# One transformer layer: gated recurrence, self-attention, cross-attention and feed-forward

A Trainium2 kernel in Tile, and a series of changes to it. Each change is traced through the code, then its result is given.

The kernel runs one layer over 512 tokens of width 1024; matmul operands are mostly split into a float32r high part and a remainder, and `mm3` sums three products of the parts in PSUM. Generators such as `hgrn_core`, `attention` and `attention_filler` emit a stretch of instructions and yield its estimated cost, and `weave` resumes the stream that has done the smallest share of its total. Weights arrive by DMA, are split into `wh` and `wl` ahead of use and are handed out in order by `unit` and `take`. Results leave PSUM through ScalarE and VectorE into SBUF tiles that rotate through tagged slots such as `big`, `th` and `tq`, while each PSUM tag has two banks. The framework generates the semaphores, and tiles of one tag take their slots in the order of their first writes in the code.

## The inputs

The reference program's inputs, by name, type and shape:

~~~text
x: float32 [1, 512, 1024]
mem: float32 [1, 256, 1024]
pre_mix_g: float32 [1, 1024]
w_in: float32 [1, 1024, 3328]
q_norm_g: float32 [1, 64]
k_norm_g: float32 [1, 64]
hg_lb: float32 [2, 2, 512]
hg_out_norm_g: float32 [1, 128]
w_out: float32 [1, 1024, 1024]
post_mix_g: float32 [1, 1024]
pre_x_g: float32 [1, 1024]
mem_norm_g: float32 [1, 1024]
w_xq: float32 [1, 1024, 1024]
w_xkv: float32 [1, 1024, 2048]
w_xo: float32 [1, 1024, 1024]
post_x_g: float32 [1, 1024]
pre_ffn_g: float32 [1, 1024]
w_up: float32 [1, 1024, 5632]
conv_w: float32 [1, 3, 5632]
conv_b: float32 [1, 5632]
w_down: float32 [1, 2816, 1024]
post_ffn_g: float32 [1, 1024]
~~~

## The kernel

This version passes the check below. Parts that the changes do not touch are left out, as marked.

~~~python
from collections import deque
from contextlib import ExitStack
import numpy as np
import concourse.bass as bass
import concourse.tile as tile
from concourse import mybir
F32 = mybir.dt.float32
F32R = mybir.dt.float32r
BF16 = mybir.dt.bfloat16
U8 = mybir.dt.uint8
ACT = mybir.ActivationFunctionType
ALU = mybir.AluOpType
AX = mybir.AxisListType
PSUM = bass.MemoryType.PSUM
P = 128
D = 1024
T = 512
NB = T // P
KC = D // P
M = 256
MB = M // P
FF = 2816
NF = FF // P
EPS = 1e-6
UP_S = (6, 8, 10, 12, 14, 16, 18)
N_MIX, N_WHOLE = 66, 110 - 2 * len(UP_S)
N_DOWN = N_WHOLE + 4 * len(UP_S)
N_UNITS = N_DOWN + 42
NP = NF // 2
GROUPS = ((0, 4), (4, 8), (8, NP))
PRODUCTS = (("w11", "b"), ("t2", "s"), ("t1", "c"), ("w22", "o"), ("t3", "s"), ("t4", "c"), ("w21", "b"))
SUMS = (("t1", "w11", "w12"), ("t3", "w22", "w12"), ("t2", "w22", "t1"), ("t4", "w21", "t2"))
BLOCKS = ("w11", "w12", "w21", "w22")
UP_PRODUCTS = (("w11", 0), ("w22", 1), ("t2", 0), ("w21", 1), ("t3", 1), ("t1", 0), ("t4", 0))
LAY_AHEAD, LOAD_AHEAD = 3, (7, 5)
SIDES_AT = (19, 20)
LOW_FROM = {"diag": 0, "side": 512}
SEEDS_AT = frozenset(range(28, 46)) | frozenset(range(60, 66))
ADDS_AT = frozenset(range(56, 62))
NEG_GROUP = frozenset((p, 1) for p in (2, 5, 6))
AHEAD = 3
HOLD_BLOCK = 4
TURN_STEP, MEM_TURN, UP_TURN = 0, (0, 4), (0, 2)
NEG_SCALAR = frozenset(range(9, 33))
NEG_POOL = frozenset(range(33, 42))
CORE_SHARE, ATT_LEAD = 53.0, 4.0
KEY_TURNS = {1: (0, 1), 2: (2, 3)}
WARM, SPREAD_STEP = 4, 2
LEVELS = (1, 2, 4, 8, 16, 32, 64)
ASK = 3
MIX_ORDER = (0, 2, 3, 1)
TMP_BUFS = {'ta': 4, 'th': 4, 'tq': 3}
def pat(t, off, dims):
    a = t[:]
    return bass.AP(tensor=a.tensor, offset=a.offset + off, ap=[list(a.ap[0])] + [list(d) for d in dims])
class Act:
    def __init__(self, hi, lo):
        self.hi, self.lo = hi, lo
    def get(self, kc, sl):
        n = next(h for h in self.hi if h is not None).shape[1]
        return self.hi[kc // n][:, kc % n, sl], self.lo[kc // n][:, kc % n, sl]
def weave(*streams):
    live = [[g, 0.0, float(total)] for g, total in streams]
    while live:
        live.sort(key=lambda s: s[1] / s[2])
        for s in live:
            try:
                step = next(s[0])
            except StopIteration:
                live.remove(s)
                break
            if step is not None:
                s[1] += step
                break
        else:
            raise RuntimeError("no stream can go on")
def layer(tc, io, out):
    nc = tc.nc
    ctx = ExitStack()
    pool = lambda name, **k: ctx.enter_context(tc.tile_pool(name=name, **k))
    const = pool("const", bufs=1)
    ps = pool("ps", bufs=2, space=PSUM)
    sm = pool("sm", bufs=24)
# ... lines 84 to 90 left out
    def small():
        return sm.tile([P, 16], F32, name="small", tag="small")
    def bank(tag):
        return ps.tile([P, 512], F32, name="ps_" + tag, tag=tag)
    def big(shape, dt=F32):
        return b8.tile(shape, dt, name="big", tag="big")
    def tmp2(shape=(P, 512), dt=F32, tag="ta"):
        return t2.tile(list(shape), dt, name="tmp2", tag=tag, bufs=TMP_BUFS[tag])
    def tmp4(shape, dt=F32):
        return t4.tile(shape, dt, name="tmp4", tag="tmp4")
    def split(hi, lo, src, eng=None):
        nc.scalar.copy(hi, src)
        (eng or nc.vector).tensor_sub(lo, src, hi.bitcast(F32))
    def split_scaled(hi, lo, src, factor):
        nc.scalar.mul(hi, src, factor)
        nc.vector.scalar_tensor_tensor(out=lo, in0=src, scalar=factor, in1=hi.bitcast(F32), op0=ALU.mult,
                                       op1=ALU.subtract)
    def half(c):
        return slice(c * 512, c * 512 + 512)
# ... lines 110 to 112 left out
    def weight_block(name, cols):
        if name in BLOCKS:
            return io["wd"][BLOCKS.index(name)][:, cols]
        return sums[name][cols.start // 1024][:, :cols.stop - cols.start]
    def width(u):
        return slice(u * 1024, min(u * 1024 + 1024, NP * 512))
# ... lines 119 to 130 left out
    def raw_room(i):
        if i < N_DOWN:
            rooms[0] += 1
            if rooms[0] % 4 >= 2 and i >= N_MIX + 6:
                return tmp4([P, 1024])
            return rawp.tile([P, 1024], F32, name="raw", tag="raw")
        k = (i - N_DOWN) % 4
        if k < 2:
            return rawp.tile([P, 1024], F32, name="raw", tag="raw")
        if k == 2:
            spare[0] = big([P, 2, 1024])
        return spare[0][:, k - 2, :]
    def source(i):
        kind, n = plan[i]
        return io["w"][n] if kind == "w" else io["wu"][n, ("diag", "side").index(kind)]
# ... lines 146 to 160 left out
    def add_blocks(kind, raw, ahead):
        if kind == "diag":
            both = vp.tile([P, 1024], F32, name="both", tag="vv")
# ... lines 164 to 174 left out
    def issue():
# ... lines 176 to 183 left out
        wh = wp.tile([P, 1024], F32R, name="wh", tag="wh")
        wl = wp.tile([P, 1024], F32R, name="wl", tag="wl")
# ... lines 186 to 205 left out
    def plan_sums(out_name, first_name, second_name, u):
        n = width(u).stop - width(u).start
        def seed():
            t = dram.tile([P, n + 32], F32, name="sum_%s_%d" % (out_name, u), tag="sum_%s_%d" % (out_name, u))[:, :n]
            sums.setdefault(out_name, []).append(t)
            with tc.issue_after(last_load[0]):
                nc.sync.dma_start(t, weight_block(first_name, width(u)))
        seeds.append(seed)
        adds.append(lambda: nc.gpsimd.dma_start(sums[out_name][u], weight_block(second_name, width(u)),
                                                accum_op=ALU.add))
# ... lines 216 to 219 left out
    def issue_ahead():
        while issued[0] < min(hold[0], taken[0] + AHEAD):
            issue()
        while N_MIX + 4 <= taken[0] and loaded[0] < min(N_UNITS, taken[0] + LOAD_AHEAD[loaded[0] >= N_DOWN]):
            raws.append(load_w())
    def unit(n):
        taken[0] += 1
        issue_ahead()
        wh, wl = pending.popleft()
        return wh.rearrange("p (k n) -> p k n", k=n), wl.rearrange("p (k n) -> p k n", k=n)
    def take():
        taken[0] += 1
        issue_ahead()
        return pending.popleft()
    def mm3(o, a, b, start, stop, again=False):
        nc.tensor.matmul(o, a[0], b[0], start=start, stop=False, skip_group_check=again)
        nc.tensor.matmul(o, a[0], b[1], start=False, stop=False, skip_group_check=again)
        last_mm[0] = nc.tensor.matmul(o, a[1], b[0], start=False, stop=stop, skip_group_check=again).ins
    def blk(b):
        return slice(b * P, (b + 1) * P)
    def rows_bc(src, n):
        return src[None, :].to_broadcast([P, n])
    def gains(*names, eng=None):
        g = big([P, 2, D])
        for i, name in enumerate(names):
            (eng or nc.gpsimd).dma_start(g[:, i, :], rows_bc(io[name], D))
        return [g[:, i, :] for i in range(len(names))]
    def rstd_of(ss, n, width, r=None):
        r = small() if r is None else r
        nc.gpsimd.tensor_scalar(r[:, :n], ss, 1.0 / width, EPS, op0=ALU.mult, op1=ALU.add)
        last_pow[0] = nc.gpsimd.tensor_tensor(out=r[:, :n], in0=r[:, :n], in1=nhalf[:, :n], op=ALU.pow).ins
        return r
    R = 8
    def rstd_part(ss, i, last):
        nc.gpsimd.tensor_scalar(ss[:, i + 4:i + 5], ss[:, i:i + 1], 1.0 / D, ss[:, i + 3:i + 4] if i else EPS,
                                op0=ALU.mult, op1=ALU.add)
        if last:
            last_pow[0] = nc.gpsimd.tensor_tensor(out=ss[:, R:R + 1], in0=ss[:, i + 4:i + 5], in1=nhalf[:, 0:1],
                                                  op=ALU.pow).ins
    def scale_rows(xb, r, g, h, c):
        nc.vector.scalar_tensor_tensor(out=h[:, half(c)], in0=xb[:, half(c)], scalar=r, in1=g[:, half(c)],
                                       op0=ALU.mult, op1=ALU.mult)
    def turn_in(h, act, b, tags):
        for c in range(2):
            o = bank(tags[c]).rearrange("p (k n) -> p k n", k=4)
            for k in range(4):
                nc.tensor.transpose(o[:, k, :], h[:, blk(c * 4 + k)], ident)
            hi, lo = act.hi, act.lo
            if len(hi) == 2:
                split(hi[c][:, :, blk(b)], lo[c][:, :, blk(b)], o)
            else:
                split(hi[0][:, c * 4:c * 4 + 4, blk(b)], lo[0][:, c * 4:c * 4 + 4, blk(b)], o)
    def row_rstd(xb, h):
        ss = small()
        nc.scalar.activation(h, xb, ACT.Square, accum_out=ss[:, 0:1])
        return rstd_of(ss[:, 0:1], 1, D)[:, 0:1]
    def residual_part(ss, y, g, i, cols, last, tag="ta"):
        n = cols.stop - cols.start
        yg = tmp2(tag=tag)[:, :n]
        nc.scalar.activation(yg, y, ACT.Square, accum_out=ss[:, i:i + 1])
        rstd_part(ss, i, last)
        nc.vector.tensor_mul(yg, y, g[:, cols])
        return yg, cols
    def residual_add(ss, part, xb):
        yg, cols = part
        nc.vector.scalar_tensor_tensor(out=xb[:, cols], in0=yg, scalar=ss[:, R:R + 1], in1=xb[:, cols],
                                       op0=ALU.mult, op1=ALU.add)
    def between(x, g_post, g_pre, act):
        def first(b, y):
            ss = small()
            return ss, residual_part(ss, y, g_post, 0, half(0), False, "th")
# ... lines 291 to 302 left out
    def new_act():
        return Act([big([P, 4, T], F32R) for _ in range(2)], [big([P, 4, T], F32R) for _ in range(2)])
    def room_x():
        xt = [big([P, 2, D]) for _ in range(2)]
        return [xt[b // 2][:, b % 2, :] for b in range(NB)]
    def load_x():
        x = room_x()
        for b in range(NB):
            nc.sync.dma_start(x[b], io["x"][blk(b), :])
        return x
    MM = 0.216
    def proj_fm(act, n, tag, use):
        o = bank(tag)
        w = unit(8)
        for kc in range(8):
            mm3(o[:, :n], (w[0][:, kc, :], w[1][:, kc, :]), act.get(kc, slice(0, n)), kc == 0, kc == 7)
            if kc % 2 and kc < 7:
                yield 6 * MM * n / 512
        use(o)
        yield 6 * MM * n / 512
    def proj_tm(act, tags, use, n=512):
        o = [bank(t) for t in tags]
        nk = 1024 // n
        for j in range(8 // nk):
            w = unit(nk)
            for b in range(len(tags)):
                for k in range(nk):
                    kc = nk * j + k
                    mm3(o[b][:, :n], act.get(kc, blk(b)), (w[0][:, k, :], w[1][:, k, :]), kc == 0, kc == 7)
                if kc == 7:
                    use(b, o[b])
                yield 3 * nk * MM * n / 512
    y_tags = ("b", "b", "c", "c"), ("s", "s", "o", "o")
    def res_step(o, act, b, j, w, first, last):
        for k in range(2):
            mm3(o, act.get(2 * j + k, blk(b)), (w[0][:, k, :], w[1][:, k, :]), first and k == 0, last and k == 1)
    def res_first(act, order, ready):
        y0 = [bank(t) for t in y_tags[0]]
        for i, j in enumerate(order):
            while not ready(j):
                yield None
            w = unit(2)
            for b in range(NB):
                res_step(y0[b], act, b, j, w, i == 0, i == 3)
                yield 6 * MM
        return y0
    def res_second(act, order, y0, done):
        y1 = [bank(t) for t in y_tags[1]]
        hold[0] = taken[0] + 4
        ws = [unit(2) for _ in range(4)]
        got = [done[0](b, y0[b]) for b in range(NB)]
        turns = deque()
        for b in range(NB + 1):
            for i, j in enumerate(order):
                if b < NB:
                    res_step(y1[b], act, b, j, ws[i], i == 0, i == 3)
                if 1 < b < NB and i == TURN_STEP:
                    turns.popleft()()
            if b:
                turns.append(done[1](b - 1, got[b - 1], y1[b - 1]))
            if b == HOLD_BLOCK:
                hold[0] = N_UNITS
                issue_ahead()
        return turns
    def drain(g):
        for _ in g:
            pass
    ident = const.tile([P, P], F32, name="ident")
    gcol = const.tile([P, KC], F32, name="gcol")
    ones = const.tile([P, P], F32, name="ones")
    nhalf = const.tile([P, 16], F32, name="nhalf")
    mark = const.tile([P, 1], F32, name="mark")
    warm = tmp2()
    xt = [big([P, 4, T]) for _ in range(2)]
    nc.scalar.dma_start(gcol, io["gx"])
    nc.gpsimd.memset(ones, 1.0)
    nc.vector.memset(warm[:, :256], 0.0)
    nc.gpsimd.memset(nhalf, -0.5)
    nc.scalar.copy(small(), nhalf)
    def load_xt(kc, n):
        nc.sync.dma_start(xt[kc // 4][:, kc % 4:kc % 4 + n, :], io["xt"][:, kc:kc + n, :])
    raw = rawp.tile([P, 1024], F32, name="raw", tag="raw")
    for c in range(2):
        load_xt(c, 1)
        nc.sync.dma_start(raw[:, half(c)], io["w"][0][:, half(c)])
    loaded[0] = 1
    w_raw = [raw]
    load_xt(2, 2)
    w_raw.append(load_w())
    load_xt(4, 2)
    load_xt(6, 2)
    warm_ps = bank("b")
    for _ in range(WARM):
        nc.tensor.matmul(warm_ps[:, :256], ones, warm[:, :256], start=True, stop=True)
    hT = new_act()
    after = []
    def split_x(kc):
        src = xt[kc // 4][:, kc % 4, :]
        hi, lo = hT.get(kc, slice(0, T))
        cast = nc.scalar.mul(hi, src, gcol[:, kc:kc + 1]).ins
        rest = nc.vector.scalar_tensor_tensor(out=lo, in0=src, scalar=gcol[:, kc:kc + 1], in1=hi.bitcast(F32),
                                              op0=ALU.mult, op1=ALU.subtract).ins
        return cast, rest
    def split_w(wh, wl, raw):
        cast = (nc.scalar.copy if after else nc.vector.tensor_copy)(wh, raw).ins
        return cast, nc.vector.tensor_sub(wl, raw, wh.bitcast(F32)).ins
    def in_turn(make, *args):
        with ExitStack() as stack:
            for ins in after:
                stack.enter_context(tc.issue_after(ins))
            after[:] = make(*args)
    v_ps = [bank(t) for t in "soso"]
    xr = room_x()
    ws = []
    for j in range(4):
        if j >= 2:
            w_raw.append(load_w())
        wh = wp.tile([P, 1024], F32R, name="wh", tag="wh")
        wl = wp.tile([P, 1024], F32R, name="wl", tag="wl")
        for k in range(2):
            parts = [(split_x, 2 * j + k), (split_w, wh[:, half(k)], wl[:, half(k)], w_raw[j][:, half(k)])]
            for part in parts if after else parts[::-1]:
                in_turn(*part)
        for k in range(2):
            kc = 2 * j + k
            for a, w in ((0, wh), (0, wl), (1, wh)):
                for b in range(NB):
                    nc.tensor.matmul(v_ps[b], hT.get(kc, blk(b))[a], w[:, half(k)],
                                     start=kc == 0 and a == 0 and w is wh, stop=kc == 7 and a == 1)
    nc.sync.dma_start(ident, io["ident"])
    for b in range(NB):
        nc.sync.dma_start(xr[b], io["x"][blk(b), :])
    ident_r = const.tile([P, P], F32R, name="ident_r")
    nc.vector.tensor_copy(ident_r, ident)
# ... lines 437 to 439 left out
    rx = const.tile([P, 2 * NB], F32, name="rx")
    for b in range(NB):
        nc.scalar.activation(tmp4([P, D]), xr[b], ACT.Square, accum_out=rx[:, b:b + 1])
    r = rstd_of(rx[:, :NB], NB, D, rx[:, NB:])
    diag_r = tmp2((P, NB, P), tag="th")
    for b in range(NB):
        nc.vector.tensor_scalar(diag_r[:, b, :], ident, r[:, b:b + 1], None, op0=ALU.mult)
    r_bc = big([P, T])
    def spread_r():
        r_ps = bank("c")
        with tc.issue_after(last_mm[0]):
            for b in range(NB):
                nc.tensor.matmul(r_ps[:, blk(b)], ones, diag_r[:, b, :], start=True, stop=True)
        copied = nc.scalar.copy(r_bc, r_ps).ins
        hold[0] = N_UNITS
        with tc.issue_after(copied):
            issue_ahead()
        for b in range(NB):
            put_v(b, v_ps[b])
    masks = const.tile([P, len(LEVELS), P], U8, name="masks")
    masks_f = tmp4([P, len(LEVELS), P])
    lbt = const.tile([P, 2, 2, 4], F32, name="lbt")
    og = const.tile([P, 1], F32, name="og")
    cw = const.tile([P, 2 * NF, 4], F32, name="cw")
    qkg = const.tile([P, 2, 64], F32, name="qkg")
    with tc.issue_after(last_load[0]):
        nc.sync.dma_start(lbt, io["hg_lb"])
        nc.sync.dma_start(og, io["hg_out_norm_g"][:, None])
        nc.sync.dma_start(masks_f, io["masks"])
        nc.sync.dma_start(qkg[:, 0, :], rows_bc(io["q_norm_g"], 64))
        nc.sync.dma_start(qkg[:, 1, :], rows_bc(io["k_norm_g"], 64))
        nc.sync.dma_start(cw, io["conv"])
    nc.gpsimd.tensor_copy(masks, masks_f)
    lb = const.tile([P, 2, 4], F32, name="lb")
    oml = const.tile([P, 2, 4], F32, name="oml")
    lmx = const.tile([P, 2, 4], F32, name="lmx")
    nc.vector.tensor_max(lmx, lbt[:, :, 0, :], lbt[:, :, 1, :])
    nc.vector.tensor_sub(lbt, lbt, lmx[:, :, None, :].to_broadcast([P, 2, 2, 4]))
    nc.scalar.activation(lbt, lbt, ACT.Exp)
    nc.vector.tensor_add(lmx, lbt[:, :, 0, :], lbt[:, :, 1, :])
    nc.vector.reciprocal(lmx, lmx)
    nc.vector.tensor_mul(lb, lbt[:, :, 0, :], lmx)
    nc.vector.tensor_scalar(oml, lb, -1.0, 1.0, op0=ALU.mult, op1=ALU.add)
    v = big([P, NB, T])
    mix = Act([None] * 4, [None] * 4)
    def pair(act, i):
        t = big([P, 2, 2, T], F32R)
        act.hi[i], act.lo[i] = t[:, 0], t[:, 1]
    sg_box, heads, qkv, rec_done, last_gate = [], {}, {}, [0], [None]
    def put_v(b, o):
        nc.scalar.mul(v[:, b, :], o, r[:, b:b + 1])
    def scaled(put):
        def use(o):
            z = tmp2()
            nc.vector.tensor_mul(z, o, r_bc)
            put(z)
        return use
    def put_sg(b, o):
        if not sg_box:
            sg_box.append(big([P, NB, T]))
        s = tmp2()
        nc.scalar.activation(s, o, ACT.Sigmoid, scale=r[:, b:b + 1])
        nc.vector.scalar_tensor_tensor(out=sg_box[0][:, b, :], in0=o, scalar=r[:, b:b + 1], in1=s,
                                       op0=ALU.mult, op1=ALU.mult)
        sg_box.append(b)
    def hgrn_in(h, between=()):
        qk = big([P, 2, 2, T])
        tt = big([P, 2048])
        q = tmp2(tag="tq")
        def put_q(z):
            nc.scalar.activation(q, z, ACT.Sigmoid)
            nc.vector.tensor_mul(q, z, q)
        def put_f(d):
            def put(z):
                f = tt[:, d * T:(d + 1) * T]
                k = qk[:, 1, d, :]
                nc.scalar.activation(f, z, ACT.Sigmoid)
                nc.scalar.activation(k, z, ACT.Sigmoid, scale=-1.0)
                last_gate[0] = nc.scalar.activation(f, f, ACT.Identity, scale=oml[:, d, h:h + 1],
                                                    bias=lb[:, d, h:h + 1]).ins
                nc.vector.scalar_tensor_tensor(out=qk[:, 0, 1 - d, :], in0=f, scalar=oml[:, d, h:h + 1], in1=q,
                                               op0=ALU.mult, op1=ALU.mult)
            return put
        for put in (put_q, put_f(0), put_f(1)):
            yield from proj_fm(hT, T, "b", scaled(put))
            for job in between[:3]:
                job()
            between = between[3:]
        heads[h] = (q, qk, tt)
    def hgrn_core(h):
        while h not in heads:
            yield None
        q, qk, tt = heads[h]
        room = big([P, 2048])
        a = room[:, 0:1024].rearrange("p (s w n) -> p s w n", s=NB, w=2)
        kt = room[:, 1024:1536].rearrange("p (s n) -> p s n", s=NB)
        st = room[:, 1536:1792].rearrange("p (g n) -> p g n", g=2)
        diag = a[:, :, 0, :]
        ksum, kc, qc = [tmp2(tag="th") for _ in range(3)]
        nc.scalar.mul(ksum, qk[:, 1, 0, :], oml[:, 0, h:h + 1])
        nc.vector.scalar_tensor_tensor(out=ksum, in0=qk[:, 1, 1, :], scalar=oml[:, 1, h:h + 1], in1=ksum,
                                       op0=ALU.mult, op1=ALU.add)
        for side, to in ((1, kc), (0, qc)):
            (nc.vector.tensor_copy if (h, side) == (1, 0) else nc.scalar.copy)(
                to, pat(qk, side * 2 * T, [[2, T // 2], [T + 1, 2]]))
        o = bank("c").rearrange("p (b n) -> p b n", b=NB)
        for b in range(NB):
            nc.tensor.matmul(o[:, b, :], ksum[:, blk(b)], q[:, blk(b)], start=True, stop=True)
        nc.scalar.copy(diag, o)
        yield 1.0
        toff = 0
        for i, m in enumerate(LEVELS + (128, 256)):
            if m <= 64:
                if m > 1:
                    kc = tmp2(tag="th")
                    nc.scalar.copy(kc, pat(qk, 2 * T, [[2 * m, T // (2 * m)], [T + m, 2], [1, m]]))
                o = bank("c").rearrange("p (b n) -> p b n", b=NB)
                for b in range(NB):
                    nc.tensor.matmul(o[:, b, :], kc[:, blk(b)], qc[:, blk(b)] if m == 1 else
                                     pat(qk, b * P, [[2 * m, P // (2 * m)], [T + m, 2], [1, m]]),
                                     start=True, stop=True)
            elif m == 128:
                o = bank("c").rearrange("p (b n) -> p b n", b=NB)
                for sb in range(NB):
                    tb = sb ^ 1
                    nc.tensor.matmul(o[:, sb, :], qk[:, 1, sb % 2, blk(sb)], qk[:, 0, tb % 2, blk(tb)],
                                     start=True, stop=True)
            else:
                o = bank("c").rearrange("p (b n) -> p b n", b=NB)
                for sb in range(NB):
                    nc.tensor.transpose(o[:, sb, :], qk[:, 1, sb // 2, blk(sb)], ident)
                nc.scalar.copy(kt, o)
                yield 0.5
                o = bank("c")[:, :256].rearrange("p (g n) -> p g n", g=2)
                for sb in range(NB):
                    nc.tensor.matmul(o[:, sb // 2, :], kt[:, sb, :], v[:, sb, blk(h)],
                                     start=sb % 2 == 0, stop=sb % 2 == 1)
                nc.scalar.copy(st, o)
                yield 1.0
                break
            nblk = T // m
            npair = nblk // 2
            for s, off, gap in ((1, 1, nblk - 1), (0, nblk + 1, -(nblk + 1))):
                c = pat(qk, s * 2 * T, [[2 * m, npair], [T + m, 2], [1, m]])
                nc.vector.tensor_tensor(out=c, in0=c, in1=pat(tt, toff + off, [[2, npair], [gap, 2], [0, m]]),
                                        op=ALU.mult)
            if m < 128:
                src = tt[:, toff:toff + 2 * nblk].rearrange("p (i two) -> p two i", two=2)
                toff += 2 * nblk
                nc.vector.tensor_mul(tt[:, toff:toff + nblk], src[:, 0, :], src[:, 1, :])
                nc.vector.copy_predicated(diag, masks[:, i:i + 1, :].to_broadcast([P, NB, P]), o)
            else:
                nc.scalar.copy(a[:, :, 1, :], o)
            yield 1.0
        o = bank("c").rearrange("p (b n) -> p b n", b=NB)
        for tb in range(NB):
            nc.tensor.matmul(o[:, tb, :], a[:, tb, 0, :], v[:, tb, blk(h)], start=True, stop=False)
            nc.tensor.matmul(o[:, tb, :], a[:, tb ^ 1, 1, :], v[:, tb ^ 1, blk(h)], start=False, stop=False)
            nc.tensor.matmul(o[:, tb, :], qk[:, 0, tb // 2, blk(tb)], st[:, 1 - tb // 2, :], start=False, stop=True)
        on = tmp2((P, NB, P), tag="th")
        ss = small()
        for b in range(NB):
            nc.scalar.activation(on[:, b, :], o[:, b, :], ACT.Square, accum_out=ss[:, b:b + 1])
        r = rstd_of(ss[:, :NB], NB, P)
        yield 3.0
        while len(sg_box) < 1 + NB:
            yield None
        for b in range(NB):
            nc.vector.scalar_tensor_tensor(out=on[:, b, :], in0=o[:, b, :], scalar=r[:, b:b + 1],
                                           in1=sg_box[0][:, b, blk(h)], op0=ALU.mult, op1=ALU.mult)
        o = bank("c").rearrange("p (b n) -> p b n", b=NB)
        for b in range(NB):
            nc.tensor.transpose(o[:, b, :], on[:, b, :], ident)
        if h % 2 == 0:
            pair(mix, 2 + h // 2)
        split_scaled(*mix.get(4 + h, slice(0, T)), o.rearrange("p b n -> p (b n)"), og[:, 0:1])
        rec_done[0] += 1
        yield 0.5
    def rope_tables():
        rope, cs = qkv["tables"][:, 0:4], qkv["tables"][:, 4:6]
        with tc.issue_after(last_gate[0]):
            for b in range(NB):
                nc.scalar.mul(cs[:, :, b, :], cs[:, :, b, :], r[:, b:b + 1])
        nc.vector.tensor_scalar(qkg[:, 0, :], qkg[:, 0, :], 0.125, None, op0=ALU.mult)
        for i in range(2):
            nc.vector.tensor_mul(rope[:, 2 * i], cs[:, 0], qkg[:, None, i, :].to_broadcast([P, NB, 64]))
            gs = pat(qkg, i * 64 + 1, [[0, NB], [2, 32], [-1, 2]])
            nc.vector.tensor_tensor(out=rope[:, 2 * i + 1].rearrange("p b (i two) -> p b i two", two=2),
                                    in0=cs[:, 1].rearrange("p b (i two) -> p b i two", two=2), in1=gs, op=ALU.mult)
        return rope
    def norm_rope(z, nh, which, b):
        n = nh * 64
        rope = qkv["rope"]
        u = tmp2()
        nc.scalar.activation(u[:, :n], z, ACT.Square, scale=r[:, b:b + 1])
        ss = small()
        nc.vector.tensor_reduce(ss[:, :nh], u[:, :n].rearrange("p (h d) -> p h d", h=nh), axis=AX.X, op=ALU.add)
        rz = rstd_of(ss[:, :nh], nh, 64)
        xn = tmp2()
        x3 = xn[:, :n].rearrange("p (h d) -> p h d", h=nh)
        st = rope[:, 2 * which + 1, b, :]
        ss4 = st.rearrange("p (i two) -> p i two", two=2)[:, None].to_broadcast([P, nh, 32, 2])
        nc.vector.tensor_tensor(out=u[:, :n].rearrange("p (h i two) -> p h i two", h=nh, two=2),
                                in0=pat(z, 1, [[64, nh], [2, 32], [-1, 2]]), in1=ss4, op=ALU.mult)
        ct = rope[:, 2 * which, b, :][:, None, :].to_broadcast([P, nh, 64])
        nc.vector.tensor_tensor(out=x3, in0=z.rearrange("p (h d) -> p h d", h=nh), in1=ct, op=ALU.mult)
        nc.vector.tensor_add(xn[:, :n], xn[:, :n], u[:, :n])
        nc.vector.tensor_tensor(out=x3, in0=x3, in1=rz[:, :nh, None].to_broadcast([P, nh, 64]), op=ALU.mult)
        return x3
    def put_kv(b, z):
        vv = qkv["vv"]
        split_scaled(vv[:, b, :, 0, :], vv[:, b, :, 1, :], z[:, 128:256].rearrange("p (h d) -> p h d", h=2), r[:, b:b + 1])
        kr = norm_rope(z[:, 0:128], 2, 1, b)
        if "kd" not in qkv:
            qkv["kd"] = big([P, NB, 2, 2, 2, 64], F32R)
        kd = qkv["kd"][:, b]
        (nc.vector.tensor_copy if b == NB - 1 else nc.scalar.copy)(
            kd[:, :, 0], kr[:, :, None, :].to_broadcast([P, 2, 2, 64]))
        nc.vector.tensor_tensor(out=kd[:, :, 1], in0=kr[:, :, None, :].to_broadcast([P, 2, 2, 64]),
                                in1=kd[:, :, 0].bitcast(F32), op=ALU.subtract)
    def turn_k(b):
        o = bank(tm_tags[b]).rearrange("p (k n) -> p k n", k=4)
        kd4 = qkv["kd"][:, b].rearrange("p a b c d -> p (a b) (c d)")
        for i in range(4):
            nc.tensor.transpose(o[:, i, :].bitcast(F32R), kd4[:, i, :], ident_r)
        nc.scalar.copy(qkv["kT"][:, :, blk(b)], o)
    def load_tables():
        qkv["tables"] = big([P, 6, NB, 64])
        nc.scalar.dma_start(qkv["tables"][:, 4:6], io["rope"])
    def open_qkv():
        qkv["rope"] = rope_tables()
        qkv["kT"] = big([P, 4, T], F32R)
        qkv["vv"] = vp.tile([P, NB, 2, 2, 64], F32R, name="vv", tag="vv")
        qkv["qT"] = [big([P, 4, T], F32R) for _ in range(2)]
    def rope_q(b, z):
        qr = norm_rope(z, 8, 0, b)
        qs = tmp4([P, 8, 2, 64], F32R)
        split(qs[:, :, 0, :], qs[:, :, 1, :], qr)
        return qs.rearrange("p h a d -> p h (a d)")
    def turn_q(b, q3):
        for g in range(2):
            o = bank("c").rearrange("p (k n) -> p k n", k=4)
            for i in range(4):
                nc.tensor.transpose(o[:, i, :].bitcast(F32R), q3[:, 4 * g + i, :], ident_r)
            if g:
                nc.vector.tensor_copy(qkv["qT"][g][:, :, blk(b)], o)
            else:
                nc.scalar.copy(qkv["qT"][g][:, :, blk(b)], o)
    tm_tags = ("s", "s", "o", "o")
    kv = {}
    def mem_load():
        kv["g"], = gains("mem_norm_g", eng=nc.scalar)
        kv["rows"] = big([P, MB, D])
        for b in range(MB):
            nc.scalar.dma_start(kv["rows"][:, b, :], io["mem"][blk(b), :])
    def mem_norm():
        for b in range(MB):
            m = kv["rows"][:, b, :]
            r = row_rstd(m, tmp4([P, D]))
            for c in range(2):
                scale_rows(m, r, kv["g"], m, c)
    def mem_turn():
        kv["m"] = Act([big([P, 8, M], F32R)], [big([P, 8, M], F32R)])
        for b in range(MB):
            turn_in(kv["rows"][:, b, :], kv["m"], b, "so")
    def mix_projections():
        mem_load()
# ... lines 707 to 715 left out
        def rope_job(b):
            return lambda: roped.__setitem__(b, rope_q(b, zs[b]))
        def turn_job(b):
            return lambda: turn_q(b, roped[b])
        jobs = [rope_job(0), rope_job(1)]
        for b in range(NB):
# ... lines 722 to 726 left out
    def cores():
        for h in range(3):
            yield from hgrn_core(h)
# ... lines 730 to 732 left out
    weave((mix_projections(), 100.0), (cores(), CORE_SHARE))
    kT, vv, qT = qkv["kT"], qkv["vv"], qkv["qT"]
    scaled = [0]
    def softmax(s, n, width):
        s3 = s.rearrange("p (n k) -> p n k", n=n)
        mx = small()
        nc.vector.tensor_reduce(mx[:, :n], s3, axis=AX.X, op=ALU.max, negate=True)
        e = tmp2((P, n, width), tag="tq")
        for i in range(n):
            nc.scalar.activation(e[:, i, :], s3[:, i, :], ACT.Exp, bias=mx[:, i:i + 1], accum_out=mx[:, 2 + i:3 + i])
        nc.vector.reciprocal(mx[:, 4:4 + n], mx[:, 2:2 + n])
        for i in range(n):
            scaled[0] += 1
            if scaled[0] % 3:
                nc.scalar.mul(e[:, i, :], e[:, i, :], mx[:, 4 + i:5 + i])
            else:
                nc.vector.tensor_scalar(e[:, i, :], e[:, i, :], mx[:, 4 + i:5 + i], None, op0=ALU.mult)
        return e
    att_done, turned = [0], [False]
    def attention():
        probs, pts, atts = {}, {}, {}
        def scores(i):
            h, qb = divmod(i, 4)
            s = bank("s")
            for c in range(2):
                nc.tensor.matmul(s, qT[h // 4][:, h % 4, blk(qb)], kT[:, 2 * (h // 4) + c, :],
                                 start=c == 0, stop=c == 1)
            probs[i] = softmax(s, 1, 512)
        def turn(i):
            if i % 4 == 0:
                pts[i // 4] = [big([P, 4, T], F32R) for _ in range(2)]
            (hi, lo), e = pts[i // 4], probs.pop(i)
            o = bank("o").rearrange("p (k n) -> p k n", k=4)
            for c in range(4):
                nc.tensor.transpose(o[:, c, :], e[:, 0, blk(c)], ident)
            split(hi[:, :, blk(i % 4)], lo[:, :, blk(i % 4)], o)
        def weigh(h):
            pt = pts.pop(h)
            if h % 2 == 0:
                atts[h // 2] = tmp2()
            att = atts[h // 2]
            o = bank("o")
            for c in range(4):
                for j in range(2):
                    nc.tensor.matmul(o, vv[:, c, h // 4].rearrange("p a d -> p (a d)"), pt[j][:, c, :],
                                     start=c + j == 0, stop=c == 3 and j == 1)
            low, high = slice(0, 64), slice(64, 128)
            dst, oth = (low, high) if h % 2 == 0 else (high, low)
            nc.scalar.copy(att[dst, :], o[oth, :])
            nc.vector.tensor_add(att[dst, :], o[dst, :], att[dst, :])
            if h % 2:
                if h % 4 == 1:
                    pair(mix, h // 4)
                split(*mix.get(h // 2, slice(0, T)), att)
                att_done[0] += 1
        n = 8 * NB
        yield ATT_LEAD
        while not turned[0]:
            yield None
        for i in range(n + 3):
            if i < n:
                scores(i)
            if 2 <= i <= n + 1:
                turn(i - 2)
            if i % 4 == 2 and i > 4:
                weigh(i // 4 - 1)
            yield 1.1
    def put_kx(c):
        def put(o):
            split(*kv["k"].get(c, slice(0, M)), o[:, :M])
        return put
    def put_vx(c):
        t = big([P, 2, MB, T], F32R)
        kv["v", c] = Act([t[:, 0]], [t[:, 1]])
        def put(b, o):
            split(*kv["v", c].get(b, slice(0, T)), o)
        return put
    def attention_filler():
        kv["k"] = Act([None] * 2, [None] * 2)
        for c in range(8):
            if c % 4 == 0:
                t = big([P, 2, 4, M], F32R)
                kv["k"].hi[c // 4], kv["k"].lo[c // 4] = t[:, 0], t[:, 1]
            for step in proj_fm(kv["m"], M, "b", put_kx(c)):
                yield step
# ... lines 818 to 820 left out
        yield from proj_tm(kv["m"], "bb", put_vx(0))
        kv["y0"] = yield from res_first(mix, MIX_ORDER, lambda j: rec_done[0] == 4 if j >= 2 else att_done[0] >= 2 * j + 2)
    weave((hgrn_core(3), 22.0), (attention(), 46.0), (attention_filler(), 52.0))
    x = load_x()
# ... lines 825 to 833 left out
    def put_qx(c):
        def put(o):
            hi, lo = qx.get(c, slice(0, T))
            nc.scalar.mul(hi, o, 0.0625)
            nc.vector.scalar_tensor_tensor(out=lo, in0=o, scalar=0.0625, in1=hi.bitcast(F32),
                                           op0=ALU.mult, op1=ALU.subtract)
        return put
    def queries():
        for c in range(8):
            if c % 2 == 0:
                pair(qx, c // 2)
            yield from proj_fm(hT, T, "b", put_qx(c))
            asked[0] = c + 1
        kv["x0"] = yield from res_first(ox, range(4), lambda j: heads_done[0] > j)
    def cross():
        probs, pts = {}, {}
        def scores(i):
            h, g = divmod(i, 2)
            s = bank("s")
            for j in range(2):
                for c in range(2):
                    mm3(s[:, j * 256:j * 256 + 256], qx.get(2 * h + c, blk(2 * g + j)),
                        kx.get(2 * h + c, slice(0, M)), c == 0, c == 1)
            probs[i] = softmax(s, 2, 256)
        def turn(i):
            h, g = divmod(i, 2)
            if g == 0:
                pts[h] = big([P, 2, MB, T], F32R)
            pt, e = pts[h], probs.pop(i)
            o = bank("o").rearrange("p (k n) -> p k n", k=2)
            for c in range(MB):
                for j in range(2):
                    nc.tensor.transpose(o[:, c, blk(j)], e[:, j, blk(c)], ident)
            cs = slice(g * 256, g * 256 + 256)
            split(pt[:, 0, :, cs], pt[:, 1, :, cs], o)
        def weigh(h):
            pt = pts.pop(h)
            pair(ox, h)
            for c in range(2):
                o = bank("o")
                for i in range(MB):
                    mm3(o, kv["v", h // 2].get(i, blk(2 * (h % 2) + c)), (pt[:, 0, i, :], pt[:, 1, i, :]), i == 0, i == MB - 1)
                split(*ox.get(2 * h + c, slice(0, T)), o)
            heads_done[0] += 1
# ... lines 878 to 894 left out
    def group_sides(g):
        n = GROUPS[g][1] - GROUPS[g][0]
        even, odd = acts[g]
        t = big([P, 2, 4, 256])
        sides.append(t)
        nc.vector.tensor_sub(t[:, 0, :n], even[:, :n, half_t[1]], odd[:, :n, half_t[1]])
        nc.vector.tensor_sub(t[:, 1, :n], even[:, :n, half_t[0]], t[:, 0, :n])
        nc.vector.tensor_sub(even[:, :n, half_t[1]], even[:, :n, half_t[1]], even[:, :n, half_t[0]])
# ... lines 903 to 922 left out
    def lay_ahead(i):
        while len(laid) < min(len(order), i):
            laid[order[len(laid)]] = left_side(*order[len(laid)])
# ... lines 926 to 966 left out
    def full_h(k):
        nc.vector.tensor_add(fulls[k], hT.hi[k].bitcast(F32), hT.lo[k].bitcast(F32))
    def sum_of_h(k):
        o, i0, i1 = of_h[k]
        nc.vector.tensor_sub(o, i0, i1)
        split(*sums_of_h[k], o)
# ... lines 973 to 978 left out
    def next_bank():
        tag_at[0] += 1
        return bank(up_tags[(tag_at[0] - 1) % 4])
# ... lines 982 to 1027 left out
    def out_part(ss, y, i, cols, last, tag="ta"):
        n = cols.stop - cols.start
        yg = tmp2(tag=tag)[:, :n]
        nc.scalar.activation(yg, y, ACT.Square, accum_out=ss[:, i:i + 1])
        rstd_part(ss, i, last)
        g0 = cols.start % 512
        nc.vector.tensor_mul(yg, y, acts[2][cols.start // 512][:, 3, g0:g0 + n])
        return yg, cols
    lay_ahead(3)
    group_sides(2)
    def products(y, p, j, w, b):
        hi, lo = laid[p, j // 4]
        ac, wc = (slice(None), j % 4, blk(b)), half(j % 2)
        mm3(y[b], (hi[ac], lo[ac]), (w[0][:, wc], w[1][:, wc]), j == 0 and p < 6, j == NP - 1, p == 6)
    def finish(b, ss, done):
        for i, part in enumerate(done):
            residual_add(ss, part, x[b])
            (nc.sync, nc.scalar)[i % 2].dma_start(out[blk(b), part[1]], x[b][:, part[1]])
# ... lines 1046 to 1095 left out
    def tm(w, c0, order=range(4)):
        w3 = w[:, c0:c0 + 512].reshape(KC, P, 512)
        for j in order:
            units.append(w3[2 * j:2 * j + 2].transpose(1, 0, 2).reshape(P, 1024))
    def fm(w, c0):
        units.append(w[:, c0:c0 + P].reshape(KC, P, P).transpose(1, 0, 2).reshape(P, 1024))
    def head(h):
        for base in (768, 1280, 1792):
            fm(w_in, base + h * P)
# ... lines 1105 to 1130 left out
def pack_up(w_up):
    w = w_up.reshape(2, 4, P, 2, NF, P).transpose(4, 0, 3, 2, 1, 5)
    w = w.reshape(NF, 4, P, 512)[list(UP_S)]
    return w[:, [0, 3, 1, 2]].reshape(len(UP_S), 2, 2, P, 512).transpose(0, 1, 3, 2, 4).reshape(len(UP_S), 2, P, 1024)
def pack_down(w_down):
    w = w_down.reshape(NP, 2, P, 2, 512).transpose(1, 3, 2, 0, 4)
    return w.reshape(4, P, NP * 512)
# ... lines 1138 to 1149 left out
def kernel(**inputs):
# ... lines 1151 to 1169 left out
    for name, arr in arrays.items():
        arr = np.ascontiguousarray(arr)
        feed[f"in_{name}_dram"] = arr
        io[name] = nc.dram_tensor(f"in_{name}_dram", arr.shape, mybir.dt.from_np(arr.dtype), kind="ExternalInput").ap()
    out = nc.dram_tensor("out_0_dram", (T, D), F32, kind="ExternalOutput").ap()
# ... lines 1175 to 1179 left out
~~~

## The check

Each version is built for the chip and then run in the instruction-level simulator with its race detector on. The run must end, and the outputs must be finite and agree with the reference within bounds. A version can fail by a data race (a PSUM bank conflict among them), a semaphore race, a deadlock, NaN or inf, wrong values, a read of memory that it has not written, or a refusal by the build. The simulator fills memory that was never written with NaN and refuses most reads of bytes that still belong to an earlier tile. Tile gives a tile its slot at its first write; tiles of one tag take their slots in the order in which the code first writes them, while other ready work may be reordered; a deadlock over slots is found when the kernel is built.

## Change 1, to the kernel above

~~~diff
--- before.py
+++ after.py
@@ -44,6 +44,7 @@
 NEG_SCALAR = frozenset(range(9, 33))
 NEG_POOL = frozenset(range(33, 42))
 CORE_SHARE, ATT_LEAD = 53.0, 4.0
+PREP = 2.0
 KEY_TURNS = {1: (0, 1), 2: (2, 3)}
 WARM, SPREAD_STEP = 4, 2
 LEVELS = (1, 2, 4, 8, 16, 32, 64)
@@ -369,12 +370,13 @@
             pass
     ident = const.tile([P, P], F32, name="ident")
     gcol = const.tile([P, KC], F32, name="gcol")
-    ones = const.tile([P, P], F32, name="ones")
+    parity = const.tile([P, P + 2], F32R, name="parity")
     nhalf = const.tile([P, 16], F32, name="nhalf")
     mark = const.tile([P, 1], F32, name="mark")
     warm = tmp2()
     xt = [big([P, 4, T]) for _ in range(2)]
     nc.scalar.dma_start(gcol, io["gx"])
+    ones = tmp2((P, P), tag="tq")
     nc.gpsimd.memset(ones, 1.0)
     nc.vector.memset(warm[:, :256], 0.0)
     nc.gpsimd.memset(nhalf, -0.5)
@@ -395,6 +397,8 @@
     for _ in range(WARM):
         nc.tensor.matmul(warm_ps[:, :256], ones, warm[:, :256], start=True, stop=True)
     hT = new_act()
+    for i in range(2):
+        nc.gpsimd.memset(parity.rearrange("p (i two) -> p i two", two=2)[:, :, i].bitcast(F32), 1.0 - i)
     after = []
     def split_x(kc):
         src = xt[kc // 4][:, kc % 4, :]
@@ -456,8 +460,8 @@
             issue_ahead()
         for b in range(NB):
             put_v(b, v_ps[b])
-    masks = const.tile([P, len(LEVELS), P], U8, name="masks")
-    masks_f = tmp4([P, len(LEVELS), P])
+    masks = const.tile([P, len(LEVELS) - 1, P], U8, name="masks")
+    masks_f = tmp4([P, len(LEVELS) - 1, P])
     lbt = const.tile([P, 2, 2, 4], F32, name="lbt")
     og = const.tile([P, 1], F32, name="og")
     cw = const.tile([P, 2 * NF, 4], F32, name="cw")
@@ -465,7 +469,7 @@
     with tc.issue_after(last_load[0]):
         nc.sync.dma_start(lbt, io["hg_lb"])
         nc.sync.dma_start(og, io["hg_out_norm_g"][:, None])
-        nc.sync.dma_start(masks_f, io["masks"])
+        nc.sync.dma_start(masks_f, io["masks"][:, 1:, :])
         nc.sync.dma_start(qkg[:, 0, :], rows_bc(io["q_norm_g"], 64))
         nc.sync.dma_start(qkg[:, 1, :], rows_bc(io["k_norm_g"], 64))
         nc.sync.dma_start(cw, io["conv"])
@@ -535,27 +539,26 @@
         kt = room[:, 1024:1536].rearrange("p (s n) -> p s n", s=NB)
         st = room[:, 1536:1792].rearrange("p (g n) -> p g n", g=2)
         diag = a[:, :, 0, :]
-        ksum, kc, qc = [tmp2(tag="th") for _ in range(3)]
+        near = room[:, 1024:2048]
+        ksum = tmp2(tag="th")
         nc.scalar.mul(ksum, qk[:, 1, 0, :], oml[:, 0, h:h + 1])
+        nc.vector.tensor_tensor(out=pat(near, T, [[2, T // 2], [1 - T, 2]]), in0=pat(qk, 0, [[2, T // 2], [T + 1, 2]]),
+                                in1=pat(qk, 3 * T + 1, [[2, T // 2], [-(T + 1), 2]]), op=ALU.mult)
         nc.vector.scalar_tensor_tensor(out=ksum, in0=qk[:, 1, 1, :], scalar=oml[:, 1, h:h + 1], in1=ksum,
                                        op0=ALU.mult, op1=ALU.add)
-        for side, to in ((1, kc), (0, qc)):
-            (nc.vector.tensor_copy if (h, side) == (1, 0) else nc.scalar.copy)(
-                to, pat(qk, side * 2 * T, [[2, T // 2], [T + 1, 2]]))
-        o = bank("c").rearrange("p (b n) -> p b n", b=NB)
-        for b in range(NB):
-            nc.tensor.matmul(o[:, b, :], ksum[:, blk(b)], q[:, blk(b)], start=True, stop=True)
-        nc.scalar.copy(diag, o)
-        yield 1.0
+        pairs = lambda t: t.rearrange("p (i two) -> p i two", two=2)
+        nc.vector.tensor_tensor(out=pat(near, 0, [[2, T // 2], [T + 1, 2]]), in0=pairs(ksum), in1=pairs(q), op=ALU.mult)
+        sides = [[tmp2(dt=F32R, tag="th") for _ in range(2)] for _ in range(2)]
+        for i in range(2):
+            split(*sides[i], near[:, i * T:i * T + T])
         toff = 0
         for i, m in enumerate(LEVELS + (128, 256)):
-            if m <= 64:
-                if m > 1:
-                    kc = tmp2(tag="th")
-                    nc.scalar.copy(kc, pat(qk, 2 * T, [[2 * m, T // (2 * m)], [T + m, 2], [1, m]]))
+            if 1 < m <= 64:
+                kc = tmp2(tag="th")
+                nc.scalar.copy(kc, pat(qk, 2 * T, [[2 * m, T // (2 * m)], [T + m, 2], [1, m]]))
                 o = bank("c").rearrange("p (b n) -> p b n", b=NB)
                 for b in range(NB):
-                    nc.tensor.matmul(o[:, b, :], kc[:, blk(b)], qc[:, blk(b)] if m == 1 else
+                    nc.tensor.matmul(o[:, b, :], kc[:, blk(b)],
                                      pat(qk, b * P, [[2 * m, P // (2 * m)], [T + m, 2], [1, m]]),
                                      start=True, stop=True)
             elif m == 128:
@@ -564,7 +567,7 @@
                     tb = sb ^ 1
                     nc.tensor.matmul(o[:, sb, :], qk[:, 1, sb % 2, blk(sb)], qk[:, 0, tb % 2, blk(tb)],
                                      start=True, stop=True)
-            else:
+            elif m == 256:
                 o = bank("c").rearrange("p (b n) -> p b n", b=NB)
                 for sb in range(NB):
                     nc.tensor.transpose(o[:, sb, :], qk[:, 1, sb // 2, blk(sb)], ident)
@@ -587,9 +590,17 @@
                 src = tt[:, toff:toff + 2 * nblk].rearrange("p (i two) -> p two i", two=2)
                 toff += 2 * nblk
                 nc.vector.tensor_mul(tt[:, toff:toff + nblk], src[:, 0, :], src[:, 1, :])
-                nc.vector.copy_predicated(diag, masks[:, i:i + 1, :].to_broadcast([P, NB, P]), o)
+                if m > 1:
+                    nc.vector.copy_predicated(diag, masks[:, i - 1:i, :].to_broadcast([P, NB, P]), o)
             else:
                 nc.scalar.copy(a[:, :, 1, :], o)
+            if m == 1:
+                yield PREP
+                o = bank("c")
+                for n in range(2):
+                    for k in range(2):
+                        nc.tensor.matmul(o, parity[:, n:n + P], sides[n][k], start=n + k == 0, stop=n + k == 2)
+                nc.scalar.copy(diag, o.rearrange("p (b n) -> p b n", b=NB))
             yield 1.0
         o = bank("c").rearrange("p (b n) -> p b n", b=NB)
         for tb in range(NB):
~~~

The own-position and level-1 scores now come from elementwise products in `near`, summed by `parity` matmuls, while `ones` becomes a `tq` tile and `masks` loses its first level. Two things are to be checked: whether `near` and the two `parity` windows put each product at its place in `diag`, and whether the `th` and `tq` slots can hold `sides` and `ones` until their last reads.

The first product writes `near[T + 2i]` from query 2i and key 2i+1, and `near[2i + 1]` from query 2i+1 and key 2i. The second writes own positions to `near[2i]` and `near[T + 2i + 1]`. The first T columns thus belong to even keys, the next T to odd keys. `parity` holds 1.0 in even columns, so the window at 0 puts the first sums into even rows of `diag`, and the window at 1, ending at column 128 of 130, puts the second into odd rows. Places outside a pair are overwritten by levels 2 to 64, whose masks, loaded from index 1, are read at `i - 1`.

Tag `th` has four slots. `ksum` is last read by the second product, before `split` writes `sides`; the `parity` matmuls read the four `sides` at `m == 1`, and the first `kc` comes at `m == 2`.

`ones` takes one of three `tq` slots. Its last printed read is in `spread_r`, which forms the `r_bc` that `scaled` needs before `put_q` writes any `q`.

The new yield also moves `weave`. `hgrn_core(3)` reaches the `c` bank of its last transposes after 2 + 1 + 6 + 1 + 1.5 + 3 = 14.5 of 22, a share of 0.659. The filler first writes `y0[3]` at 34.992 of 52, a share of 0.673, so `y0[2]` and `y0[3]` do not take both `c` slots ahead of that bank.

Verdict: it passes the check.

Result: the version passed the check.

## Change 2, on top of change 1

~~~diff
--- before.py
+++ after.py
@@ -567,7 +567,7 @@
                     tb = sb ^ 1
                     nc.tensor.matmul(o[:, sb, :], qk[:, 1, sb % 2, blk(sb)], qk[:, 0, tb % 2, blk(tb)],
                                      start=True, stop=True)
-            elif m == 256:
+            else:
                 o = bank("c").rearrange("p (b n) -> p b n", b=NB)
                 for sb in range(NB):
                     nc.tensor.transpose(o[:, sb, :], qk[:, 1, sb // 2, blk(sb)], ident)
~~~

The branch of `hgrn_core` that builds `kt` and `st` and ends the level loop is now entered by `else` instead of `elif m == 256`. Two things are to be checked: whether every `m` other than 256 is taken by an earlier condition, and whether `diag` and `a[:, :, 1, :]` are fully written before the closing matmuls read them.

`LEVELS + (128, 256)` begins with `m == 1`. The first condition is `1 < m <= 64` and the second `m == 128`, so neither takes it. In the version it starts from, `m == 1` passed all branches by and went on to the decay, the `parity` matmuls and the copy to `diag`. Under `else` it enters the last branch at once: the keys are transposed into `kt`, `st` is formed, and `break` ends the loop on its first pass.

`room` is a new `big` tile of 2048 columns. `a` is columns 0 to 1023, with `diag` as `a[:, :, 0, :]`. Up to the break only `near`, columns 1024 to 2047, and `kt` and `st` inside it have been written. The copy to `diag` stands below the break, and `nc.scalar.copy(a[:, :, 1, :], o)` is reached only at `m == 128`.

The first closing matmul, on `a[:, tb, 0, :]` with `tb == 0`, therefore reads bytes of `room` that nothing wrote. The decays and levels 2 to 128 are lost as well, but wrong sums would show only when outputs are compared, after this read.

Verdict: it reads memory that it has not written, or goes out of bounds.

Result: the version read memory that it had not written, or went out of bounds.

~~~text
RuntimeError: Attempt to read data for sbuf tensor big_479 (id: 82) accessed memory that's uninitialized
~~~

## Change 3, on top of change 1

This one passes the check and is taken as given; a later change starts from it.

~~~diff
--- before.py
+++ after.py
@@ -44,7 +44,7 @@
 NEG_SCALAR = frozenset(range(9, 33))
 NEG_POOL = frozenset(range(33, 42))
 CORE_SHARE, ATT_LEAD = 53.0, 4.0
-PREP = 2.0
+PREP = 1.5
 KEY_TURNS = {1: (0, 1), 2: (2, 3)}
 WARM, SPREAD_STEP = 4, 2
 LEVELS = (1, 2, 4, 8, 16, 32, 64)
@@ -378,6 +378,8 @@
     nc.scalar.dma_start(gcol, io["gx"])
     ones = tmp2((P, P), tag="tq")
     nc.gpsimd.memset(ones, 1.0)
+    for i in range(2):
+        nc.gpsimd.memset(parity.rearrange("p (i two) -> p i two", two=2)[:, :, i].bitcast(F32), 1.0 - i)
     nc.vector.memset(warm[:, :256], 0.0)
     nc.gpsimd.memset(nhalf, -0.5)
     nc.scalar.copy(small(), nhalf)
@@ -397,8 +399,6 @@
     for _ in range(WARM):
         nc.tensor.matmul(warm_ps[:, :256], ones, warm[:, :256], start=True, stop=True)
     hT = new_act()
-    for i in range(2):
-        nc.gpsimd.memset(parity.rearrange("p (i two) -> p i two", two=2)[:, :, i].bitcast(F32), 1.0 - i)
     after = []
     def split_x(kc):
         src = xt[kc // 4][:, kc % 4, :]
@@ -548,9 +548,15 @@
                                        op0=ALU.mult, op1=ALU.add)
         pairs = lambda t: t.rearrange("p (i two) -> p i two", two=2)
         nc.vector.tensor_tensor(out=pat(near, 0, [[2, T // 2], [T + 1, 2]]), in0=pairs(ksum), in1=pairs(q), op=ALU.mult)
-        sides = [[tmp2(dt=F32R, tag="th") for _ in range(2)] for _ in range(2)]
+        hi, lo = [tmp4([P, 2, T], F32R) for _ in range(2)]
+        split(hi, lo, near.rearrange("p (a t) -> p a t", a=2))
+        yield PREP
+        o = bank("c")
         for i in range(2):
-            split(*sides[i], near[:, i * T:i * T + T])
+            for part in (hi, lo):
+                nc.tensor.matmul(o, parity[:, i:i + P], part[:, i], start=i == 0 and part is hi, stop=i == 1 and part is lo)
+        nc.scalar.copy(diag, o.rearrange("p (b n) -> p b n", b=NB))
+        yield 1.0
         toff = 0
         for i, m in enumerate(LEVELS + (128, 256)):
             if 1 < m <= 64:
@@ -594,14 +600,8 @@
                     nc.vector.copy_predicated(diag, masks[:, i - 1:i, :].to_broadcast([P, NB, P]), o)
             else:
                 nc.scalar.copy(a[:, :, 1, :], o)
-            if m == 1:
-                yield PREP
-                o = bank("c")
-                for n in range(2):
-                    for k in range(2):
-                        nc.tensor.matmul(o, parity[:, n:n + P], sides[n][k], start=n + k == 0, stop=n + k == 2)
-                nc.scalar.copy(diag, o.rearrange("p (b n) -> p b n", b=NB))
-            yield 1.0
+            if m > 1:
+                yield 1.0
         o = bank("c").rearrange("p (b n) -> p b n", b=NB)
         for tb in range(NB):
             nc.tensor.matmul(o[:, tb, :], a[:, tb, 0, :], v[:, tb, blk(h)], start=True, stop=False)
~~~

## Change 4, on top of change 1

~~~diff
--- before.py
+++ after.py
@@ -44,7 +44,7 @@
 NEG_SCALAR = frozenset(range(9, 33))
 NEG_POOL = frozenset(range(33, 42))
 CORE_SHARE, ATT_LEAD = 53.0, 4.0
-PREP = 2.0
+PREP = 2.4
 KEY_TURNS = {1: (0, 1), 2: (2, 3)}
 WARM, SPREAD_STEP = 4, 2
 LEVELS = (1, 2, 4, 8, 16, 32, 64)
~~~

The progress that `hgrn_core` reports before its `parity` matmuls, `PREP`, rises from 2.0 to 2.4, which shifts how `weave` interleaves the streams. Two things are to be checked: whether the new order of first writes lets every shared slot, such as those of `c` and `big`, be released by earlier work, and whether `weave` always has a stream able to go on.

`weave` resumes the stream with the smallest share done. The filler's key projections yield 8 × 2.592 and its value projection 10.368, together 31.104; `res_first` then starts `y0[0]` to `y0[3]`, 1.296 apart. `weigh(3)` comes at 23.8/46 = 0.517, so `ready(0)` holds by then. `y0[2]` and `y0[3]`, both of tag `c`, are first written at 33.696/52 = 0.648 and 34.992/52 = 0.673. `hgrn_core(3)` resumes its last stretch, which transposes `on`, after 2.4 + 1 + 6 + 1 + 1.5 + 3 = 14.9, a share of 0.677. With 2.0 it stood at 0.659, ahead of `y0[3]`.

Tag `c` has two slots, and `y0[2]` and `y0[3]` now take both before the bank for those transposes. They keep them until all four `j` are added. `j == 3` reads `mix.get(7, ...)`, which `split_scaled` fills from that third bank. The bank waits for `y0`, and `y0` waits for the bank. No `big` tile enters this, since `h == 3` opens no pair.

`weave` itself goes on: if the filler yields `None` for want of `rec_done[0] == 4`, the core can step. The circle closes over slots.

Verdict: it deadlocks.

Result: the version deadlocked.

~~~text
DeadlockException: Deadlock detected!
Tile ps_c_2890 (needed by I-2891, InstMatmult from kernel.py::623) is waiting for a slot of tag 'c' of pool 'ps' (bufs=2); all of that tag's slots are held by ps_c_2789, ps_c_2790.
Tile raw_3407 (needed by I-3408, InstDMACopy from kernel.py::160) is waiting for a slot of tag 'raw' (without tag= or offset=, a tile's tag is its name) of pool 'rawp' (bufs=2); all of that tag's slots are held by raw_3395, raw_3401.
Tile wh_3397 (needed by I-3399, InstTensorCopy from kernel.py::190) is waiting for a slot of tag 'wh' (without tag= or offset=, a tile's tag is its name) of pool 'wp' (bufs=4); all of that tag's slots are held by wh_2732, wh_2793, wh_3132, wh_3181.
If the tiles on a line above must be live at the same time, raise bufs= for their tag or give some of them another tag.
[cut]
~~~

## Change 5, on top of change 3

~~~diff
--- before.py
+++ after.py
@@ -573,7 +573,7 @@
                     tb = sb ^ 1
                     nc.tensor.matmul(o[:, sb, :], qk[:, 1, sb % 2, blk(sb)], qk[:, 0, tb % 2, blk(tb)],
                                      start=True, stop=True)
-            elif m == 256:
+            else:
                 o = bank("c").rearrange("p (b n) -> p b n", b=NB)
                 for sb in range(NB):
                     nc.tensor.transpose(o[:, sb, :], qk[:, 1, sb // 2, blk(sb)], ident)
~~~

In `hgrn_core`, the branch that transposes keys into `kt`, forms `st` and breaks out of the level loop now stands under `else` rather than `elif m == 256`. Two things are to be checked: whether the pass with `m == 1` still reaches its decay update and continues to later levels, and whether `a[:, :, 1, :]` is written before the final matmuls read it.

`m` first takes the value 1. `1 < m <= 64` and `m == 128` both refuse it, so `else` takes it: the keys go through a `c` bank into `kt`, `st` is formed, and `break` leaves the loop. The decay update of `c` and the product into `tt` stand below the break, so the pass with `m == 1` never reaches them and no later level is entered.

`diag`, which is `a[:, :, 0, :]`, was filled before the loop from the `parity` matmuls, so the first closing matmul finds its operand written. `a[:, :, 1, :]` has one writer, `nc.scalar.copy(a[:, :, 1, :], o)`, reached only when `m` is 128. `room` is a new `big` tile, and `near`, `kt` and `st` lie in its columns from 1024 on.

At `tb == 0` the second closing matmul reads `a[:, tb ^ 1, 1, :]`, columns 384 to 511 of `room`, and nothing has written them. The missing decays and levels also falsify the sums, but those are compared only at the end, so the unwritten read is met first.

Verdict: it reads memory that it has not written, or goes out of bounds.

Result: the version read memory that it had not written, or went out of bounds.

~~~text
RuntimeError: Attempt to read data for sbuf tensor big_479 (id: 82) accessed memory that's uninitialized
~~~
